# A change to a kernel

A Trainium2 kernel in raw Bass. Each change is traced through the code before it is run; then its result is given, and at the end why.

## The inputs

From the reference program:

~~~python
D_MODEL = 1024
BATCH = 1
SEQ = 512
DEPTH = 2
DEC_BATCH = 8
DEC_SEQ = 1
PAST_LEN = 2048
PAGE_SIZE = 128
N_A_LAYERS = DEPTH // 2
N_B_LAYERS = DEPTH - N_A_LAYERS
SSM_GROUP = 16
SSM_GROUPS = D_MODEL // SSM_GROUP
SSM_STATE = 64
DT_MIN = 0.001
DT_MAX = 0.1
N_HEADS = 16
QK_NOPE = 64
QK_ROPE = 32
V_HEAD = 64
Q_LORA = 512
KV_LORA = 256
ROPE_THETA = 10000.0
Q_BLOCK = 128
SM_SCALE = 1.0 / math.sqrt(QK_NOPE + QK_ROPE)
NEG_INF = -1e30
PEER_HEADS = 8
N_KEYS = 128
N_EXPERTS = N_KEYS * N_KEYS
PEER_D_KEY = 256
PEER_TOPK = 16
PEER_TOKEN_BLOCK = 128
EPS = 1e-6
kernel_name = "yoco_s5_mla_peer_adaln_step"
~~~

The reference program's inputs, by name, type and shape:

~~~text
x_prompt: float32 [1, 512, 1024]
x_sample: float32 [8, 1, 1024]
state_ssm_re: float32 [1, 8, 64, 64]
state_ssm_im: float32 [1, 8, 64, 64]
cache_kv_latent: float32 [160, 128, 256]
cache_k_rope: float32 [160, 128, 32]
page_table: int32 [8, 16]
c_prompt: float32 [1, 1024]
c_sample: float32 [8, 1024]
w_mod: float32 [2, 1024, 6144]
b_mod: float32 [2, 6144]
g_norm: float32 [2, 2, 1024]
ssm_a_re: float32 [1, 64, 64]
ssm_a_im: float32 [1, 64, 64]
ssm_log_dt: float32 [1, 64]
ssm_b_re: float32 [1, 64, 64, 16]
ssm_b_im: float32 [1, 64, 64, 16]
ssm_c_re: float32 [1, 64, 16, 64]
ssm_c_im: float32 [1, 64, 16, 64]
ssm_d: float32 [1, 1024]
ssm_w_glu: float32 [1, 1024, 2048]
w_mod_kv: float32 [1024, 2048]
b_mod_kv: float32 [2048]
g_kv_norm: float32 [1024]
w_dkv: float32 [1024, 256]
g_ckv: float32 [256]
w_kr: float32 [1024, 32]
w_ukv: float32 [256, 16, 128]
w_dq: float32 [1, 1024, 512]
g_cq: float32 [1, 512]
w_uq: float32 [1, 512, 1536]
w_o: float32 [1, 1024, 1024]
peer_w_q: float32 [2, 1024, 2048]
peer_keys: float32 [2, 8, 2, 128, 128]
peer_u: float32 [2, 16384, 1024]
peer_v: float32 [2, 16384, 1024]
w_mod_final: float32 [1024, 2048]
b_mod_final: float32 [2048]
g_final: float32 [1024]
~~~

## The kernel

This version passes the check below. Parts that the changes do not touch are left out, as marked.

~~~python
from contextlib import ExitStack
import numpy as np
import concourse.bass as bass
from concourse import mybir
F32 = mybir.dt.float32
I32 = mybir.dt.int32
U32 = mybir.dt.uint32
ALU = mybir.AluOpType
ACT = mybir.ActivationFunctionType
AX = mybir.AxisListType
P = 128
D = 1024
KD = D // P
SEQ = 512
NTILE = SEQ // P
NB = 8
NC9 = 1 + NB
EPS = 1e-6
G = 64
GP = 16
# ... lines 21 to 32 left out
NH = 16
NOPE = 64
ROPE = 32
QKD = NOPE + ROPE
VH = 64
QL = 512
KVL = 256
# ... lines 40 to 47 left out
def program(nc, a):
    with ExitStack() as ctx:
# ... lines 50 to 55 left out
        psum = ctx.enter_context(nc.psum_tensor("psum", [P, 8, 512], F32))
        def at(off, n, p0=0, p1=P):
            assert off + n <= ARENA, (off, n)
            return arena[p0:p1, off:off + n]
# ... lines 60 to 70 left out
        IDENT = o; o += P
# ... lines 72 to 76 left out
        STAT = o; o += 64
# ... lines 78 to 105 left out
        ident = at(IDENT, P)
# ... lines 107 to 145 left out
        stat = at(STAT, 64)
# ... lines 147 to 237 left out
        XT = o; o += 2 * D
# ... lines 239 to 242 left out
        PMOD = o; o += 6 * D
# ... lines 244 to 255 left out
        DOTS = LAMT
        IDXP = DOTS + 4 * P
        assert IDXP + 2 * P <= R32_END
        FMOD = o; o += 2 * D
        FG = o; o += D
        HSP = o; o += D
# ... lines 262 to 296 left out
        def sums_read(t):
            return sum(8 if k % 5 < 4 else 1 for k in range(t + 1))
# ... lines 299 to 328 left out
        s_yr = sem("peer_sum_read")
        s_xn = sem("peer_out_ready")
# ... lines 331 to 336 left out
            return PH if t % 5 < 4 else PH // 4
        def slots_of(t):
            return P if t % 5 < 4 else SGRP
        def slot_no(t, m):
            layer, b = divmod(t, 5)
            return layer * (NTILE * P + SGRP) + b * P + m
        ATTENTION_STEPS = [("asq", 0), ("amean", 1), ("aroot", 1), ("anorm", 2, 3), ("aturn", 4, 5),
                           ("acopy", 5, 6), ("adkv", 6, 7), ("adq", 8, 9, 10, 11), ("alsq", 9, 13),
# ... lines 345 to 362 stand in the diff
                extra[m0 + 7].append(("turn", t, 0))
                extra[m0 + 8].append(("turn", t, 1))
                extra[m0 + 9].append(("turned", t))
                if t % 5 == 4:
                    for k in range(KD):
                        extra[m0 + 11 + k].append(("squery", t, k))
                    for m, what in enumerate(("squeried", "sturn", "sturned", "sscore", "sscored")):
                        extra[m0 + 20 + 2 * m].append((what, t))
                    return
                for m in range(4):
                    for q in range(4):
                        extra[m0 + 11 + 5 * m + q].append(("query", t, m, q))
                    wait = 0 if t == t0 and m == 0 else 1
                    extra[m0 + 15 + wait + 5 * m].append(("queried", t, m))
                    extra[m0 + 15 + 3 * wait + 5 * m].append(("score", t, m))
                    extra[m0 + 15 + 5 * wait + 5 * m].append(("scored", t, m))
# ... lines 379 to 385 left out
            for b in range(5):
                t = t0 + b
                extra = [[] for _ in range(slots_of(t))]
                if b == 0:
                    for m, steps in enumerate(first[ahead:36]):
                        extra[m // 3 if layer else m // 5] += steps
                    for h in range(1, PH):
                        for part in range(6):
                            m = 6 * (h - 1) + part
                            m = 1 + m if layer or m < 6 else 7 + int(1.5 * (m - 6))
                            extra[m].append(("top", t0, h, part))
                        if h in (1, 3, 7):
                            h0 = {1: 1, 3: 2, 7: 4}[h]
                            extra[m].append(("shift", t0, h0, h + 1))
                            extra[m + 1].append(("exps", t0, h0, h + 1))
                            extra[m + 2].append(("gates", t0, h0, h + 1))
                    if layer == 0:
                        for u in range(4, len(UNITS)):
                            m = 4 * (u - 3) - 3
                            for piece in range(4):
                                extra[m + piece].append(("glu", u, piece))
                            extra[m + 4].append(("gate", u))
                            extra[m + 5].append(("gsum", u))
                        extra[100].append(("smods",))
                if t == 1:
                    for m in range(12):
                        extra[1 + int(1.3 * m)].append(("top", t, 6 + m // 6, m % 6))
                    extra[16].append(("shift", t, 6, 8))
                    extra[17].append(("exps", t, 6, 8))
# ... lines 415 to 422 stand in the diff
                if b < 4:
                    at_ = 58 if t == 0 else 40 if b == 0 else 10
                    prep(t + 1, extra, at_)
                    at_ += 22 if b < 3 else 30
                    gap = 1.25 if t == 0 else 1.3 if b == 0 else 1.5 if b == 3 else 1.75
                    heads = 6 if t == 0 else heads_of(t + 1)
                    for m in range(6 * heads):
                        extra[at_ + int(gap * m)].append(("top", t + 1, *divmod(m, 6)))
                    at_ += int(gap * 6 * heads)
                    extra[at_].append(("shift", t + 1, 0, heads))
                    extra[at_ + 1].append(("exps", t + 1, 0, heads))
                    extra[at_ + 2].append(("gates", t + 1, 0, heads))
                if layer == 0 and b >= 3:
                    for m in range(slots_of(t)):
                        extra[m] += beside[P * (b - 3) + m]
                for m in range(slots_of(t)):
                    plan += extra[m] + [("slot", t, m)]
            plan += [("out", t0 + 4, 0), ("added", t0 + 4)]
            if layer == 0:
                for steps in beside[P + SGRP:]:
# ... lines 443 to 455 left out
        KVC = KVL + ROPE
        o = FIXED_END
        WDKV = o; o += KD * KVC
        WDQ = o; o += KD * QL
        WUQ = o; o += (QL // P) * NH * QKD
        MMOD = o; o += 4 * D
        CSN = o; o += 5 * ROPE
        MASK = o; o += P
        SMASK = o; o += NB * NB
        SUB = o; o += 1 + NB
        GCKV = o; o += KVL
        GCQ = o; o += QL
# ... lines 468 to 471 left out
        QTM = o; o += NH * SEQ
# ... lines 473 to 478 left out
        CKVT = HTR
        KRT = CKVT + 2 * (SEQ + NB)
        o = KRT + SEQ + NB
        assert o <= PMOD
# ... lines 483 to 485 left out
        PP = o; o += 2 * SEQ
        PTT = o; o += 2 * SEQ
        OO = o; o += D
        OTT = o; o += D
        QTS = LAMT
        QLT = QTS + NH * NB
        SUMS = QLT + 2 * NB * 32
        assert SUMS + 32 <= R32_END
        CK0 = o; o += KVL * 16
        ROWK = KVL * 16
        ROWR = ROPE * 16
        CK = [CK0, QTM, QTM + ROWK + ROWR]
        AXB = FMOD
        MQ = AXB + D
        MCQ = MQ + NH * QKD
        assert MCQ + QL <= HSP
        KVR = [HSP + D + KVC, HSP + D]
        assert o <= KVR[0] and KVR[0] + KVC <= ARENA
        AMH = [PMOD, PMOD + D]
        AMHT = [PMOD + 3 * D, PMOD + 4 * D]
# ... lines 506 to 511 stand in the diff
        KRS = QTM + 2 * (ROWK + ROWR)
        PB = KRS + 2 * 512
        PTB = PB + 2 * 512
        ACC = PTB + 2 * 512
        assert ACC + NB * KVL <= WV
        KTS = KT
        assert KTS + 2 * 2 * PAST <= WO
        QRZ = PP
# ... lines 520 to 530 left out
        assert o <= PTT + 2 * SEQ
        wdkv = at(WDKV, KD * KVC).rearrange("p (k n) -> p k n", k=KD)
        wdq = at(WDQ, KD * QL).rearrange("p (k n) -> p k n", k=KD)
        wuq = at(WUQ, (QL // P) * NH * QKD).rearrange("p (k n) -> p k n", k=QL // P)
        kt_ = at(KT, NH * SEQ).rearrange("p (h t) -> p h t", h=NH)
        wo = at(WO, KD * D).rearrange("p (k n) -> p k n", k=KD)
        qtm = at(QTM, NH * SEQ).rearrange("p (h t) -> p h t", h=NH)
        qts = at(QTS, NH * NB).rearrange("p (h b) -> p h b", h=NH)
        qlt = at(QLT, 2 * NB * 32).rearrange("p (c b h) -> p c b h", c=2, b=NB)
        vv = at(VV, NTILE * NH * VH).rearrange("p (i n) -> p i n", i=NTILE)
        wkt = at(WKT, NH * KVL, 0, NOPE).rearrange("p (h c) -> p h c", h=NH)
        wk = at(WK, 2 * NH * NOPE).rearrange("p (c n) -> p c n", c=2)
        wv = at(WV, 2 * NH * VH).rearrange("p (c n) -> p c n", c=2)
        ckvt = at(CKVT, 2 * (SEQ + NB)).rearrange("p (c t) -> p c t", c=2)
        csn = at(CSN, 5 * ROPE).rearrange("p (i k m) -> p i k m", i=5, k=2)
        kts = [at(KTS + i * 2 * PAST, 2 * PAST).rearrange("p (c t) -> p c t", c=2) for i in range(2)]
        krs = [at(KRS + i * 512, 512) for i in range(2)]
        pb = [at(PB + i * 512, 512) for i in range(2)]
        ptb = [at(PTB + i * 512, 512) for i in range(2)]
        acc = at(ACC, NB * KVL).rearrange("p (b c) -> p b c", b=NB)
# ... lines 551 to 556 stand in the diff
        s_mm1 = sem("attention_mods_loaded")
        s_mmr = sem("attention_mods_ready")
        s_hin = sem("attention_inputs_ready")
        s_tx = sem("attention_inputs_transposed")
        s_txc = sem("attention_input_transposes_copied")
        s_pr = sem("latent_products")
        s_tl = sem("latents_transposed")
        s_tlc = sem("latent_transposes_copied")
        s_lsq = sem("latent_squares_ready")
        s_lmn = sem("latent_means_ready")
        s_lrt = sem("latent_roots_ready")
        s_kvr = sem("latents_ready")
        s_kvs = [sem(f"latents_stored{i}") for i in range(2)]
        s_qsp = sem("head_queries_spilled")
        s_q = sem("head_query_products")
        s_qc = sem("head_queries_copied")
        s_qr = sem("head_queries_rotated")
        s_tqh = sem("head_queries_transposed")
        s_tqhc = sem("head_transposes_copied")
# ... lines 576 to 617 left out
        def out_no(t):
            return t + 1 if t < 5 else 5 + 2 * (t - 5) + 1
        block = ctx.enter_context(nc.Block())
        @block.sync
        def _(sp):
# ... lines 623 to 690 left out
            sp.dma_start(at(PMOD, 2 * D), mod_dram[0:1, 3 * D:5 * D].partition_broadcast(P)).then_inc(s_pmod, 16)
# ... lines 692 to 708 left out
            def glu_beside_experts():
# ... lines 710 to 720 left out
                sp.dma_start(at(PMOD + 3 * D, 3 * D, 0, NB), mod_dram[1:NC9, 3 * D:6 * D]).then_inc(s_pmod, 16)
                sp.wait_ge(s_out, 32 + 48)
                sp.dma_start(at(HSP, D, 0, NB), a["g_norm"][1:2, :].partition_broadcast(NB)).then_inc(s_pmod, 16)
            def peer_loads(layer):
# ... lines 725 to 727 left out
                sp.dma_start(at(PMOD + 3 * D, 3 * D, 0, NB), mod_dram[1:NC9, c0:c0 + 3 * D]).then_inc(s_pmod, 16)
# ... lines 729 to 740 left out
            def peer_tiles(layer, x_in, xs_in, x_out, xs_out):
                stage = f"peer{layer}"
                def load(t):
                    b = t % 5
                    if t % 5 >= 2:
                        sp.wait_ge(s_xn, out_no(t - 2))
                    src = x_in[P * b:P * (b + 1)] if b < 4 else xs_in
                    sp.dma_start(at(XT + (t % 2) * D, D, 0, rows_of(t)), src).then_inc(s_rld[t % 2], 16)
                def store(t):
                    b = t % 5
                    sp.wait_ge(s_xn, out_no(t) + layer)
                    dst = x_out[P * b:P * (b + 1)] if b < 4 else xs_out
# ... lines 753 to 801 left out
            def mod_rows(rows, done):
                r = slice(0, 1) if rows == P else slice(1, NC9)
                for m, c0 in ((0, 12 * D), (2, 6 * D)):
                    src = mod_dram[r, c0:c0 + 2 * D]
                    sp.dma_start(at((MMOD if rows == P else SMOD) + m * D, 2 * D, 0, rows),
                                 src.partition_broadcast(P) if rows == P else src).then_inc(done, 16)
            def gains(rows):
                for m, src in enumerate((a["g_kv_norm"], a["g_norm"][2:3, :])):
                    sp.dma_start(at(AMHT[m] if rows == P else SGAIN + m * D, D, 0, rows),
                                 src.partition_broadcast(rows)).then_inc(s_mm1, 16)
            def rows_in(j):
                sp.wait_ge(s_rst[j % 2], row_no(STORES, "peer0", j))
                sp.dma_start(at(AXB, D), x2_dram[P * j:P * (j + 1)]).then_inc(s_rld[j % 2], 16)
            def latent_store(j):
                sp.wait_ge(s_kvr, 2 * j + 1)
                kvr = at(KVR[j % 2], KVC, 0, rows5(j))
                kd, rd = ((a["out_kv_p"][P * j:P * (j + 1)], a["out_kr_p"][P * j:P * (j + 1)]) if j < 4
                          else (a["out_kv_s"], a["out_kr_s"]))
                sp.dma_start(kd, kvr[:, 0:KVL]).then_inc(s_kvs[j % 2], 16)
                sp.dma_start(rd, kvr[:, KVL:KVC]).then_inc(s_kvs[j % 2], 16)
            def queries_spill(j):
                sp.wait_ge(s_tqhc, j + 1)
                sp.dma_start(q_dram[:, j], qstg[0:QKD]).then_inc(s_qsp, 16)
            def attention_weights():
# ... lines 826 to 830 left out
                for dst, src in ((CSN, "rope_mask"), (WDKV, "w_dkv"), (WDQ, "w_dq"), (WUQ, "w_uq")):
                    n_ = a[src].shape[1]
                    sp.dma_start(at(dst, n_), a[src]).then_inc(s_mw, 16)
                sp.dma_start(at(SUB + 1, NB).bitcast(I32), a["pages"]).then_inc(s_mw, 16)
                sp.dma_start(at(GCKV, KVL), a["g_ckv"].partition_broadcast(P)).then_inc(s_mw, 16)
                sp.dma_start(at(GCQ, QL), a["g_cq"].partition_broadcast(P)).then_inc(s_mw, 16)
# ... lines 837 to 852 left out
            def attention_sync():
# ... lines 854 to 856 left out
                sp.wait_ge(s_qsp, 48)
                for j in range(NTILE - 1):
                    sp.dma_start(qtm[0:QKD, :, P * j:P * (j + 1)], q_dram[:, j]).then_inc(s_lw, 16)
# ... lines 860 to 862 left out
                for dst, src, rows in ((WK, "w_k", P), (WV, "w_v", P), (WKT, "w_kt", NOPE)):
                    n_ = a[src].shape[1]
                    sp.dma_start(at(dst, n_, 0, rows), a[src]).then_inc(s_lw, 16)
                latent_store(4)
                sp.wait_ge(s_tqh, 5)
                sp.wait_ge(s_tlc, 10)
# ... lines 869 to 890 left out
            def attention_store(j):
                sp.wait_ge(s_x3, j + 1)
                dst = x3_dram[P * j:P * (j + 1)] if j < 4 else x3s_dram
                sp.dma_start(dst, at(MX + (j % 2) * D, D, 0, rows5(j))).then_inc(s_rst[j % 2], 16)
# ... lines 895 to 899 left out
        def _(pool):
            n = [0]
            def link(ins):
                n[0] += 1
                ins.then_inc(pool_step, 1)
                pool.wait_ge(pool_step, n[0])
            pool.memset(ones, 1.0).then_inc(s_const, 1)
            pool.wait_ge(s_tabs, 1)
            shape = [P, G, GP]
# ... lines 909 to 945 left out
            def attention_pool():
                pool.wait_ge(s_tqh, 5)
                pool.wait_ge(s_tlc, 10)
                pool.tensor_copy(kt_[NOPE:QKD], at(KRT, SEQ, NOPE, QKD).unsqueeze(1).to_broadcast([ROPE, NH, SEQ])
                                 ).then_inc(s_ktr, 1)
                rows = at(SUB + 1, NB).bitcast(I32)
# ... lines 952 to 974 left out
        def _(act):
            n = [0]
            def link(ins):
                n[0] += 1
                ins.then_inc(act_step, 1)
                act.wait_ge(act_step, n[0])
# ... lines 981 to 987 left out
            act.activation(small[7], small[6], ACT.Sin, scale=-1.0, bias=stat[:, 60:61]).then_inc(s_sin, 1)
# ... lines 989 to 1007 left out
            act.activation(at(MINB, D, 0, NB), at(TMP + D, D, 0, NB), ACT.Square,
                           accum_out=stat[0:NB, 4:5]).then_inc(s_sq, 1)
            act.wait_ge(s_ms, 1)
            act.activation(stat[:, 8:13], stat[:, 8:13], ACT.Sqrt).then_inc(s_rt, 1)
# ... lines 1012 to 1036 left out
            for gp in range(2):
                act.activation(hxv[0:64, gp], hpv[64 * gp:64 * gp + 64, 0], ACT.Copy).then_inc(s_hx, 1)
# ... lines 1039 to 1046 left out
            for j in (0, 2):
                act.wait_ge(s_zt, j + 1)
                act.activation(ztv[:, j], psum[:, 2 * j:2 * j + 2, :].rearrange(
                    "p b (k s c) -> p (b k) s c", k=4, s=2), ACT.Copy).then_inc(s_zc, 1)
# ... lines 1051 to 1058 left out
            act.activation(zts, psum[:, 6, 0:KD * NB].rearrange("p (k t) -> p k t", k=KD), ACT.Copy).then_inc(s_zc, 1)
            def peer_squares(t):
# ... lines 1061 to 1067 left out
                act.activation(psum[0:R, 4:6, :].rearrange("p b n -> p (b n)"), at(XT + (t % 2) * D, D, 0, R), ACT.Square,
                               accum_out=stat[0:R, t % 2:t % 2 + 1]).then_inc(s_sq, 1)
# ... lines 1070 to 1074 left out
            def peer_turned(t):
# ... lines 1076 to 1079 left out
                act.activation(htr[:, :, 0:R], psum[:, 4:6, :].rearrange("p b (k t) -> p (b k) t", k=4)[:, :, 0:R],
                               ACT.Copy).then_inc(s_ptc, 1)
            def peer_queried(t, m):
# ... lines 1083 to 1086 left out
                act.activation(qt[m % 2][:, :, 0:R],
                               psum[:, 4 + m % 2, :].rearrange("p (h t) -> p h t", h=4)[:, :, 0:R],
                               ACT.Copy).then_inc(s_pqc, 1)
            def peer_scored(t, m):
# ... lines 1091 to 1094 left out
                act.activation(ssb[0:R, 4 * m:4 * m + 4, :].rearrange("p h n -> p (h n)"),
                               psum[0:R, 6 + m % 2, :], ACT.Copy).then_inc(s_psc, 1)
            def sample_queried(t):
                act.wait_ge(s_pq, 4 * t + 2)
                act.wait_ge(s_ps, 4 * t)
                act.activation(at(QT, 512), psum[:, 4, :], ACT.Copy).then_inc(s_pqc, 2)
            def sample_turned(t):
                act.wait_ge(s_pq, 4 * t + 4)
                act.activation(at(QT + 512, 512), psum[:, 5, :], ACT.Copy).then_inc(s_pqc, 2)
# ... lines 1104 to 1113 left out
            def expert_weight(t, m):
# ... lines 1115 to 1128 left out
                act.activation(wcol, col, ACT.Copy, scale=gate_).then_inc(s_gl, 1)
                act.wait_ge(s_gl, 2 * n_ + 2)
                if t % 5 < 4:
                    act.activation(diag[:, n_ % RING, :], eye32, ACT.Copy, scale=wcol).then_inc(s_dg, 1)
                else:
                    act.activation(diag[:, n_ % RING, 0:NB], sel8, ACT.Copy, scale=wcol).then_inc(s_dg, 1)
            def final_squares(t):
                j, R = t - 5, rows_of(t)
                act.wait_ge(s_xn, out_no(t))
                act.activation(psum[0:R, 4:6, :].rearrange("p b n -> p (b n)"), at(HT + (t % 2) * D, D, 0, R), ACT.Square,
                               accum_out=stat[0:R, 40 + j:41 + j]).then_inc(s_sq, 1)
            def final_roots(t):
                j, R = t - 5, rows_of(t)
                act.wait_ge(s_ms, norm_no("final", j))
                act.activation(stat[0:R, 45 + j:46 + j], stat[0:R, 45 + j:46 + j], ACT.Sqrt).then_inc(s_rt, 1)
            def peer_act(layer):
                for what, *which in PLAN[layer]:
# ... lines 1146 to 1175 left out
                    elif what == "acopy":
                        input_copies(*which)
                    elif what == "alsq":
                        latent_squares(*which)
                    elif what == "alroot":
                        latent_roots(*which)
                    elif what == "alcopy":
                        latent_copies(*which)
                    elif what == "aqcopy":
                        query_copies(*which)
                    elif what == "ahcopy":
                        head_copies(*which)
            def rows_at(j):
                return at(AXB, D) if j < 3 else at(HT + D, D) if j == 3 else at(HT, D, 0, NB)
            def input_squares(j, _):
                R = rows5(j)
                if j < 3:
                    act.wait_ge(s_rld[j % 2], row_no(LOADS, "attention", j))
                else:
                    act.wait_ge(s_xn, out_no(j))
                if j == 0:
                    act.wait_ge(s_mmr, 1)
                if j < 3:
                    if j:
# ... lines 1200 to 1207 stand in the diff
                act.wait_ge(s_ms, norm_no("attention", j))
                act.activation(stat[0:R, 17:18], stat[0:R, 17:18], ACT.Sqrt).then_inc(s_rt, 1)
# ... lines 1210 to 1235 stand in the diff
                    link(act.activation(ckvt[:, :, cols], psum[:, 6, 0:2 * P].rearrange(
                        "p (c t) -> p c t", c=2)[:, :, 0:R], ACT.Copy))
                    act.activation(at(KRT + P * j, R, NOPE, QKD), psum[NOPE:QKD, 6, 2 * P:2 * P + R], ACT.Copy
                                   ).then_inc(s_tlc, 1)
                else:
                    if j == 0:
                        act.wait_ge(s_g, exp_no(4, 0))
                    else:
                        act.wait_ge(s_q, j)
                    act.activation(at(MCQT, QL).rearrange("p (k t) -> p k t", k=4)[:, :, 0:R],
                                   psum[:, 7, :].rearrange("p (k t) -> p k t", k=4)[:, :, 0:R], ACT.Copy
                                   ).then_inc(s_tlc, 1)
# ... lines 1248 to 1253 stand in the diff
                R = rows5(j)
                act.wait_ge(s_tqh, j + 1)
                if j == 0:
                    act.wait_ge(s_idx, 8 * 5)
                elif j < 3:
                    act.wait_ge(s_qsp, 16 * j)
# ... lines 1260 to 1266 stand in the diff
                act.wait_ge(s_ql, 1)
                act.wait_ge(s_qz, 1)
                act.activation(qlt[:, :, :, 0:NH].rearrange("p c b h -> p c h b"),
                               psum[:, 5, 0:2 * NH * NB].rearrange("p (c h b) -> p c h b", c=2, h=NH), ACT.Copy
                               ).then_inc(s_qlc, 1)
                for h in range(0, NH, 2):
                    act.wait_ge(s_ktp, h // 2 + 1)
                    act.activation(kt_[0:NOPE, h, :], psum[0:NOPE, h // 2 % 4, :], ACT.Copy).then_inc(s_kta, 1)
                for n_ in range(NTILE * NH):
# ... lines 1276 to 1280 left out
                    act.activation(at(PP + (n_ % 2) * SEQ, w), psum[:, n_ % 2, 0:w], ACT.Exp, scale=SM_SCALE,
                                   bias=stat[:, 32 + n_ % 2:33 + n_ % 2], accum_out=at(SUMS + n_ % 16, 1)
# ... lines 1283 to 1288 left out
                for b in range(NB):
# ... lines 1290 to 1292 left out
                    act.activation(pb[b % 2], psum[:, 4 + b % 2, :], ACT.Exp, scale=SM_SCALE,
                                   bias=at(NM + b, 1), accum_out=at(LSUM + b, 1)).then_inc(s_ce, 1)
# ... lines 1295 to 1298 left out
                    act.activation(acc[:, b, :], psum[:, 7, 0:KVL], ACT.Copy).then_inc(s_col, 1)
# ... lines 1300 to 1308 left out
            def cache_copy(b, n_):
# ... lines 1310 to 1315 left out
                dst = kts[b % 2][:, n_ % 2, 512 * (n_ // 2):512 * (n_ // 2 + 1)] if n_ < 8 else krs[b % 2]
                act.activation(dst, psum[:, group % 4, :], ACT.Copy).then_inc(s_cta, 1)
# ... lines 1318 to 1321 left out
        def _(dve):
            n = [0]
            def link(ins):
                n[0] += 1
                ins.then_inc(vec, 1)
                dve.wait_ge(vec, n[0])
# ... lines 1328 to 1334 left out
            def stt(out, x, s, y, op0, op1):
                link(dve.scalar_tensor_tensor(out=out, in0=x, scalar=s, in1=y, op0=op0, op1=op1))
# ... lines 1337 to 1385 left out
            shape = [P, G, GP]
# ... lines 1387 to 1419 left out
            for gp in range(2):
                rows = slice(64 * gp, 64 * gp + 64)
# ... lines 1422 to 1425 left out
            dve.tensor_scalar(stat[:, 61:62], stat[:, 60:61], 1.0, None, ALU.mult).then_inc(s_clr, 1)
# ... lines 1427 to 1433 left out
            dve.tensor_scalar(stat[:, 8:13], stat[:, 0:5], 1.0 / D, EPS, ALU.mult, ALU.add).then_inc(s_ms, 1)
# ... lines 1435 to 1453 left out
            for r in range(NR):
# ... lines 1455 to 1457 left out
                for k in range(2):
                    for gp in range(2):
                        src = ps[64 * k:64 * k + 64, :, gp:4:2, :]
                        rows = slice(64 * gp, 64 * gp + 64)
# ... lines 1462 to 1494 left out
            dve.tensor_copy(stat[:, 61:62], stat[:, 60:61]).then_inc(s_scd, 1)
# ... lines 1496 to 1531 left out
            def glu_sum(u):
# ... lines 1533 to 1538 left out
                for c in quarters:
                    rows = slice(0, P) if j < 4 else slice(32 * c, 32 * c + NB)
# ... lines 1541 to 1585 left out
            def best16(chains, half):
# ... lines 1587 to 1589 left out
                for m, step in enumerate(steps[0:3] if half == 0 else steps[3:5]):
                    for c in chains:
# ... lines 1592 to 1594 left out
                        step(*c).then_inc(vec, 1)
# ... lines 1596 to 1658 left out
            def expert_dot(t, m):
# ... lines 1660 to 1666 left out
                dve.scalar_tensor_tensor(out=u, in0=u, scalar=1.0, in1=h, op0=ALU.mult, op1=ALU.mult,
                                         accum_out=at(DOTS + (t % 2) * 2 * P + m, 1)).then_inc(s_dots, 1)
            def peer_out(t, i):
# ... lines 1670 to 1672 left out
                for c in range(2):
                    r, cols = slice(32 * i, 32 * i + 32), 512 * c
                    if t % 5 < 4:
                        dve.tensor_tensor(at(HT + (t % 2) * D + cols, 512, r.start, r.stop), acc_of(t, i, c),
                                          at(PMOD + 2 * D + cols, 512, r.start, r.stop), ALU.mult).then_inc(s_yr, 1)
                if t % 5 == 4:
                    dve.tensor_tensor(at(HT + (t % 2) * D, D, 0, R), psum[64 * (t % 2):64 * (t % 2) + R, 0:2, :].rearrange("p b n -> p (b n)"),
                                      at(PMOD + 5 * D, D, 0, R), ALU.mult).then_inc(s_yr, 1)
            def peer_added(t):
                R = rows_of(t)
                y, x = at(HT + (t % 2) * D, D, 0, R), at(XT + (t % 2) * D, D, 0, R)
                dve.wait_ge(s_yr, sums_read(t))
                dve.tensor_tensor(y, y, x, ALU.add).then_inc(s_xn, 1)
# ... lines 1686 to 1708 left out
            def final_shifted(t):
                j, R = t - 5, rows_of(t)
                y = at(FOUT, D, 0, R)
                dve.tensor_tensor(y, y, at(FMOD if j < 4 else FMODS, D, 0, R), ALU.add).then_inc(s_xn, 1)
# ... lines 1713 to 1758 left out
            def rotate(x1, x2, cos, sin, shape):
                n_ = shape[1] * shape[2] if len(shape) == 3 else shape[1]
                t = [at(ROT + i * 256, n_, 0, shape[0]) for i in range(4)]
                if len(shape) == 3:
                    t = [v_.rearrange("p (h m) -> p h m", h=shape[1]) for v_ in t]
                both(*[dve.tensor_tensor(t_, x, y, ALU.mult)
                       for t_, x, y in zip(t, (x1, x2, x1, x2), (cos, sin, sin, cos))])
                return t
# ... lines 1767 to 1777 left out
            def input_means(j, _):
                R = rows5(j)
                dve.wait_ge(s_sq, norm_no("attention", j))
                dve.tensor_scalar(stat[0:R, 17:18], stat[0:R, 16:17], 1.0 / D, EPS, ALU.mult, ALU.add).then_inc(s_ms, 1)
            def input_norms(j, m):
                R = rows5(j)
                x = at(AXB, D) if j < 3 else at(HT + D, D) if j == 3 else at(HT, D, 0, NB)
                mods = MMOD if j < 4 else SMOD
                st = stat[0:R, 17:18]
# ... lines 1787 to 1800 stand in the diff
            def latents(j, part):
                R = rows5(j)
# ... lines 1803 to 1836 stand in the diff
                link(dve.tensor_copy(at(ROT, NB), pages.bitcast(I32)))
                dve.tensor_scalar(pages.bitcast(I32), at(ROT, NB), 8.0, at(SUB, 1), ALU.mult, ALU.add
                                  ).then_inc(s_pix, 1)
                dve.wait_ge(s_tqhc, 5)
                dve.memset(at(QLT, 2 * NB * 32), 0.0).then_inc(s_qz, 1)
                for h in range(1, NH, 2):
                    dve.wait_ge(s_ktp, h // 2 + 1)
                    dve.tensor_copy(kt_[0:NOPE, h, :], psum[NOPE:P, h // 2 % 4, :]).then_inc(s_ktv, 1)
# ... lines 1845 to 1849 left out
                for n_ in range(NTILE * NH + 1):
                    if n_ < NTILE * NH:
# ... lines 1852 to 1854 left out
                        nm = stat[:, 32 + n_ % 2:33 + n_ % 2]
# ... lines 1856 to 1859 left out
                    if n_ >= 1:
# ... lines 1861 to 1866 left out
                        dve.tensor_copy(at(PTT + (m % 2) * SEQ, w), psum[:, 2 + m % 2, 0:w]).then_inc(s_Tc, 1)
# ... lines 1868 to 1874 left out
                for j in range(4):
                    dve.tensor_copy(qrz[32 * j:32 * j + 32, :, j, 0:NH],
                                    qts[NOPE:QKD].rearrange("p h b -> p b h")).then_inc(s_rq, 1)
# ... lines 1878 to 1899 left out
            def cache_copy(b, n_):
# ... lines 1901 to 1906 left out
                dst = kts[b % 2][:, n_ % 2, 512 * (n_ // 2):512 * (n_ // 2 + 1)] if n_ < 8 else krs[b % 2]
                dve.tensor_copy(dst, psum[:, group % 4, :]).then_inc(s_ctv, 1)
            def new_scores():
                shape = [NB, NB, 32]
# ... lines 1911 to 1973 left out
        def _(pe):
# ... lines 1975 to 2149 left out
            def expert_value(t, m):
                R, n_ = rows_of(t), slot_no(t, m)
                r, last = n_ % RING, m == slots_of(t) - 1
                if m == 0 and t >= 2:
                    pe.wait_ge(s_yr, sums_read(t - 2))
                pe.wait_ge(s_dg, n_ + 1)
                if t % 5 < 4:
                    for c in range(2):
                        for i in range(4):
                            rows = slice(32 * i, 32 * i + 32)
                            ins = pe.matmul(acc_of(t, i, c), diag[rows, r, :],
                                            ring[r][rows, D + 512 * c:D + 512 * (c + 1)],
# ... lines 2162 to 2170 left out
            def peer_pe(layer):
                for what, *which in PLAN[layer]:
                    if what == "turn":
                        peer_turn(*which)
                    elif what == "glu":
                        glu_piece(*which)
                    elif what == "aturn":
                        input_transposes(*which)
                    elif what == "adkv":
                        latent_products(which[0], 0, which[1], 2)
                    elif what == "adq":
                        latent_products(which[0], 1, which[1], 4)
                    elif what == "alturn":
# ... lines 2184 to 2189 stand in the diff
                        peer_query(*which)
                    elif what == "score":
                        peer_score(*which)
                    elif what == "squery":
                        sample_query(*which)
                    elif what == "sturn":
                        sample_turn(*which)
                    elif what == "sscore":
                        sample_score(*which)
                    elif what == "slot":
                        expert_value(*which)
            def input_transposes(j, m):
# ... lines 2202 to 2210 stand in the diff
                                       h[:, P * k:P * (k + 1)], ident[0:R, 0:R])
                ins.then_inc(s_tx, 1)
            def latent_products(j, m, piece, pieces):
                R = rows5(j)
                w, n_ = ((wdkv, KVC), (wdq, QL))[m]
                if piece == 0:
                    if j == 0:
                        pe.wait_ge(s_mw, 144)
                    pe.wait_ge(s_txc, 2 * j + m + 1)
                for k in range(KD // pieces * piece, KD // pieces * (piece + 1)):
                    ins = pe.matmul(psum[0:R, 4 + m, 0:n_], mht[m][:, k, 0:R], w[:, k, :], start=(k == 0),
# ... lines 2222 to 2230 stand in the diff
                    for c in range(2):
                        pe.transpose(psum[:, 6, P * c:P * c + R], kvr[:, P * c:P * (c + 1)], ident[0:R, 0:R])
                    ins = pe.transpose(psum[0:QKD, 6, 2 * P:2 * P + R], kvr[:, KVC - QKD:KVC], ident[0:R, 0:R])
                else:
                    for k in range(QL // P):
                        ins = pe.transpose(psum[:, 7, P * k:P * k + R], at(MCQ + P * k, P, 0, R), ident[0:R, 0:R])
                ins.then_inc(s_tl, 1)
            def head_queries(j, piece):
                R = rows5(j)
                if piece == 0:
                    pe.wait_ge(s_tlc, 2 * j + 2)
                cqt = at(MCQT, QL).rearrange("p (k t) -> p k t", k=4)
                c = piece // 2
                for k in range(2 * (piece % 2), 2 * (piece % 2) + 2):
                    ins = pe.matmul(psum[0:R, 4 + c, :], cqt[:, k, 0:R], wuq[:, k, 512 * c:512 * (c + 1)],
                                    start=(k == 0), stop=(k == QL // P - 1))
                if piece == 5:
                    ins.then_inc(s_q, 1)
            def head_transposes(j, part):
                R = rows5(j)
                if part == 0:
                    pe.wait_ge(s_qr, j + 1)
                for h in range(8 * part, 8 * part + 8):
                    ins = pe.transpose(psum[0:QKD, 4 + h // 4, P * (h % 4):P * (h % 4) + R],
                                       at(MQ + QKD * h, QKD, 0, R), ident[0:R, 0:R])
                if part:
                    ins.then_inc(s_tqh, 1)
            def attention_pe():
                pe.wait_ge(s_lw, LATE_HEADS)
                pe.wait_ge(s_tqhc, 5)
# ... lines 2261 to 2265 left out
                pe.wait_ge(s_tlc, 10)
# ... lines 2267 to 2357 left out
                pe.transpose(psum[0:NB, 4, P:2 * P], at(LSUM, NB), ident).then_inc(s_mg, 1)
                pe.wait_ge(s_mg, 4)
                pe.transpose(psum[:, 5, 0:NB], at(EX, P, 0, NB), ident[0:NB, 0:NB]).then_inc(s_mg, 1)
# ... lines 2361 to 2376 left out
            def cache_turn(b, n_):
# ... lines 2378 to 2383 left out
                for j in range(4):
                    if n_ < 8:
                        rows = at(ck + (4 * (n_ // 2) + j) * KVL + P * (n_ % 2), P)
                    else:
                        rows = at(CKR[b % 3] + j * P, P)
# ... lines 2389 to 2427 left out
def host_inputs(i):
# ... lines 2429 to 2440 left out
    cols = [twice(i["ssm_a_re"][0].T), twice(i["ssm_a_im"][0].T), np.broadcast_to(i["ssm_log_dt"][0][None], (P, G))]
# ... lines 2442 to 2491 left out
    for n, shape in outs.items():
# ... lines 2493 to 2500 left out
~~~

## The check

Each version is built for the chip and then run in the instruction-level simulator with its race detector on. The run must end, and the outputs must be finite and agree with the reference within bounds. A version can fail by a data race, a semaphore race, a deadlock, NaN or inf, wrong values, a read of memory that it has not written, or a refusal by the build. The simulator fills memory that was never written with NaN and refuses most reads of bytes that still belong to an earlier tile. The race detector takes semaphore waits and drains, with what follows from them, as order. Queue order serves between TensorE's matmuls and transposes, except in the row-tile case below; on another engine it does not order a compute instruction's write after an earlier compute instruction's read, whatever the distance. It also counts as data races, when nothing orders them, two engines on one PSUM bank and 32-partition quadrant, reads included; two matmuls from different row tiles of one tiling mode into one bank and quadrant; and two Pool instructions in which different Q7 cores both read or both write the same 16 partitions, the cores being counted from each operand's start partition. A wait on an engine's compute instruction covers its earlier compute instructions. Most reads of SBUF or PSUM bytes last written under another tensor's name are refused, padding included.

## Change 1, to the kernel above

~~~diff
--- before.py
+++ after.py
@@ -345,18 +345,24 @@
                            ("almean", 14), ("alroot", 14), ("alat", 15, 16), ("alturn", 16, 17),
                            ("alcopy", 17, 18), ("auq", 19, 20, 21, 22, 23, 24), ("aqcopy", 25),
                            ("arot", 26, 27), ("ahturn", 28, 29), ("ahcopy", 30)]
+        SAMPLE_STEPS = [("asq", 0), ("amean", 0), ("aroot", 0), ("anorm", 2, 3), ("aturn", 3, 4), ("acopy", 4, 5),
+                        ("sadkq", 6), ("alsq", 8, 9), ("almean", 10), ("alroot", 10), ("alat", 11, 12),
+                        ("alturn", 13, 14), ("alcopy", 14, 15), ("sauq", 20), ("aqcopy", 21), ("arot", 22, 23),
+                        ("sahturn", 25), ("ahcopy", 26)]
         def peer_plan(layer):
             t0 = 5 * layer
             plan = []
             beside = [[] for _ in range(256)]
             if layer == 0:
                 beside[44].append(("amods", P, 1))
-                beside[145].insert(0, ("amods", NB, 2))
-                for j, m0 in enumerate((46, 73, 100, 134, 161)):
+                beside[138].append(("amods", NB, 2))
+                for j, m0 in enumerate((46, 73, 100, 132)):
                     for step, *ms in ATTENTION_STEPS:
-                        early = j == 4 and step in ("asq", "amean", "aroot", "anorm")
                         for i, m in enumerate(ms):
-                            beside[146 + m if early else m0 + m].append((step, j, i))
+                            beside[m0 + m].append((step, j, i))
+                for step, *ms in SAMPLE_STEPS:
+                    for i, m in enumerate(ms):
+                        beside[138 + m].append((step, 4, i))
             def prep(t, extra, m0):
                 for m, what in enumerate(("squares", "means", "roots", "norm", "shifted")):
                     extra[m0 + m].append((what, t))
@@ -415,8 +421,8 @@
                     extra[18].append(("gates", t, 6, 8))
                 if b:
                     for i in range(4):
-                        extra[1 + i].append(("out", t - 1, i))
-                    extra[5].append(("added", t - 1))
+                        extra[1 + i // 2 if t == 4 else 1 + i].append(("out", t - 1, i))
+                    extra[3 if t == 4 else 5].append(("added", t - 1))
                     if layer:
                         for m, what in enumerate(("fsquares", "fmeans", "froots", "final", "shifted_out")):
                             extra[min(6 + m, slots_of(t) - 1)].append((what, t - 1))
@@ -506,6 +512,14 @@
         MCQT = CAND
         ROT = MODB
         QSTG = SSB
+        SMH = [HSP, AXB]
+        SMHT = KRT + SEQ + NB
+        SCQT = SMHT + 2 * KD * NB
+        assert SCQT + QL // P * NB <= PMOD
+        SMQ = QSTG
+        SMCQ = QSTG + QL
+        SJUNK = QSTG + 2 * QL
+        HG = NH // 4
         SMOD = RINGP + 4 * 2 * D
         SGAIN = RINGP
         CKR = [MHT + D, CK[1] + ROWK, CK[2] + ROWK]
@@ -551,6 +565,8 @@
         qrz = at(QRZ, NB * P).rearrange("p (b j h) -> p b j h", b=NB, j=4)
         olt = at(OLT, 2 * NH * NB).rearrange("p (c h b) -> p c h b", c=2, h=NH)
         mht = [at(AMHT[i], D).rearrange("p (k t) -> p k t", k=KD) for i in range(2)]
+        smht = at(SMHT, 2 * KD * NB).rearrange("p (m k t) -> p m k t", m=2, k=KD)
+        scqt = at(SCQT, QL // P * NB).rearrange("p (k t) -> p k t", k=QL // P)
         qstg = at(QSTG, NH * P).rearrange("p (h t) -> p h t", h=NH)
         q_dram = nc.dram_tensor("head_queries", (QKD, NTILE - 1, NH, P), F32, kind="Internal").ap()
         s_mw = sem("attention_weights_loaded")
@@ -1200,8 +1216,8 @@
                         act.wait_ge(s_pr, 2 * j)
                     junk = at(AMHT[0], D)
                 else:
-                    act.wait_ge(s_xn, out_no(3))
-                    junk = at(XT + D, D, 0, R)
+                    act.wait_ge(s_qsp, 48)
+                    junk = at(SJUNK, D, 0, R)
                 act.activation(junk, rows_at(j), ACT.Square, accum_out=stat[0:R, 16:17]).then_inc(s_sq, 1)
             def input_roots(j, _):
                 R = rows5(j)
@@ -1210,26 +1226,46 @@
             def input_copies(j, m):
                 R = rows5(j)
                 act.wait_ge(s_tx, 2 * j + m + 1)
+                if j == 4:
+                    act.activation(smht[:, m], psum[:, 3 * m, 0:KD * NB].rearrange(
+                        "p (k t) -> p k t", k=KD), ACT.Copy).then_inc(s_txc, 1)
+                    return
                 if j:
                     act.wait_ge(s_pr, 2 * (j - 1) + m + 1)
                 act.activation(mht[m][:, :, 0:R], psum[:, 4 + 2 * m:6 + 2 * m, :].rearrange(
                     "p b (k t) -> p (b k) t", k=4)[:, :, 0:R], ACT.Copy).then_inc(s_txc, 1)
             def latent_squares(j, m):
                 R = rows5(j)
-                act.wait_ge(s_pr, 2 * j + m + 1)
+                act.wait_ge(s_pr, 2 * j + (m + 1 if j < 4 else 2))
+                n_ = (KVL, QL)[m]
+                if j == 4:
+                    rows = slice(32 * m, 32 * m + NB)
+                    act.activation(at(SJUNK + 512 * m, n_, rows.start, rows.stop), psum[rows, 1, 0:n_], ACT.Square,
+                                   accum_out=stat[rows, 18 + m:19 + m]).then_inc(s_lsq, 1)
+                    return
                 if j:
                     act.wait_ge(s_tqh, j)
-                n_ = (KVL, QL)[m]
                 act.activation(at(MQ + 512 * m, n_, 0, R), psum[0:R, 4 + m, 0:n_], ACT.Square,
                                accum_out=stat[0:R, 18 + m:19 + m]).then_inc(s_lsq, 1)
             def latent_roots(j, _):
                 R = rows5(j)
                 act.wait_ge(s_lmn, j + 1)
+                R = P if j == 4 else R
                 act.activation(stat[0:R, 20:22], stat[0:R, 20:22], ACT.Sqrt).then_inc(s_lrt, 1)
             def latent_copies(j, m):
                 R = rows5(j)
                 cols = slice(P * j, P * j + R)
                 act.wait_ge(s_tl, 2 * j + m + 1)
+                if j == 4 and m:
+                    act.activation(scqt, psum[:, 3, 0:QL // P * NB].rearrange("p (k t) -> p k t", k=QL // P),
+                                   ACT.Copy).then_inc(s_tlc, 1)
+                    return
+                if j == 4:
+                    link(act.activation(ckvt[:, :, cols], psum[:, 2, 0:2 * NB].rearrange("p (c t) -> p c t", c=2),
+                                        ACT.Copy))
+                    act.activation(at(KRT + P * j, R, NOPE, QKD), psum[NOPE:QKD, 2, 2 * NB:3 * NB], ACT.Copy
+                                   ).then_inc(s_tlc, 1)
+                    return
                 if m == 0:
                     if j == 0:
                         act.wait_ge(s_ps, 20)
@@ -1248,6 +1284,9 @@
             def query_copies(j, _):
                 R = rows5(j)
                 act.wait_ge(s_q, j + 1)
+                if j == 4:
+                    act.activation(at(SMQ, HG * QKD), psum[:, 3, 0:HG * QKD], ACT.Copy).then_inc(s_qc, 1)
+                    return
                 act.activation(at(MQ, NH * QKD, 0, R), psum[0:R, 4:7, :].rearrange("p b n -> p (b n)"), ACT.Copy
                                ).then_inc(s_qc, 1)
             def head_copies(j, _):
@@ -1260,7 +1299,12 @@
                 else:
                     act.wait_ge(s_xn, 5)
                     act.wait_ge(s_mmr, 2)
-                dst = qstg[0:QKD] if j < 3 else qtm[0:QKD, :, P * j:P * (j + 1)] if j == 3 else qts[0:QKD]
+                if j == 4:
+                    act.activation(qts[0:QKD].rearrange("p (g h) b -> p g h b", g=4),
+                                   psum[0:QKD, 0, :].rearrange("p (h g t) -> p g h t", h=HG, g=4)[:, :, :, 0:NB],
+                                   ACT.Copy).then_inc(s_tqhc, 1)
+                    return
+                dst = qstg[0:QKD] if j < 3 else qtm[0:QKD, :, P * j:P * (j + 1)]
                 act.activation(dst, psum[0:QKD, 4:8, :].rearrange("p b (h t) -> p (b h) t", h=4)[:, :, 0:R],
                                ACT.Copy).then_inc(s_tqhc, 1)
             def attention_act():
@@ -1787,14 +1831,17 @@
                 if m == 0:
                     dve.wait_ge(s_rt, norm_no("attention", j))
                     link(dve.reciprocal(st, st))
-                if j:
+                if 0 < j < 4:
                     dve.wait_ge(s_tx, 2 * (j - 1) + m + 1)
-                h = at(AMH[m], D, 0, R)
+                if j == 4:
+                    dve.wait_ge(s_yr, sums_read(4))
+                h = at((AMH if j < 4 else SMH)[m], D, 0, R)
                 stt(h, x, st, at(mods + (2 * m + 1) * D, D, 0, R), ALU.mult, ALU.mult)
                 dve.tensor_tensor(h, h, at(mods + 2 * m * D, D, 0, R), ALU.add).then_inc(s_hin, 1)
             def latent_means(j, _):
                 R = rows5(j)
                 dve.wait_ge(s_lsq, 2 * j + 2)
+                R = P if j == 4 else R
                 link(dve.tensor_scalar(stat[0:R, 20:21], stat[0:R, 18:19], 1.0 / KVL, EPS, ALU.mult, ALU.add))
                 dve.tensor_scalar(stat[0:R, 21:22], stat[0:R, 19:20], 1.0 / QL, EPS, ALU.mult, ALU.add
                                   ).then_inc(s_lmn, 1)
@@ -1803,34 +1850,39 @@
                 m_ = ROPE // 2
                 if part == 0:
                     dve.wait_ge(s_lrt, j + 1)
-                    link(dve.reciprocal(stat[0:R, 20:22], stat[0:R, 20:22]))
+                    all_ = P if j == 4 else R
+                    link(dve.reciprocal(stat[0:all_, 20:22], stat[0:all_, 20:22]))
                     kvr = at(KVR[j % 2], KVC, 0, R)
+                    kv = psum[0:R, 4 if j < 4 else 1, 0:KVC]
                     if j >= 2:
                         dve.wait_ge(s_kvs[j % 2], 32 * (j // 2))
                         dve.wait_ge(s_tl, 2 * (j - 2) + 1)
-                    stt(kvr[:, 0:KVL], psum[0:R, 4, 0:KVL], stat[0:R, 20:21], at(GCKV, KVL, 0, R), ALU.mult, ALU.mult)
-                    t = rotate(psum[0:R, 4, KVL:KVL + m_], psum[0:R, 4, KVL + m_:KVC], csn[0:R, j, 0], csn[0:R, j, 1],
-                               [R, m_])
+                    stt(kvr[:, 0:KVL], kv[:, 0:KVL], stat[0:R, 20:21], at(GCKV, KVL, 0, R), ALU.mult, ALU.mult)
+                    t = rotate(kv[:, KVL:KVL + m_], kv[:, KVL + m_:KVC], csn[0:R, j, 0], csn[0:R, j, 1], [R, m_])
                     tt(kvr[:, KVL:KVL + m_], t[0], t[1], ALU.subtract)
                     dve.tensor_tensor(kvr[:, KVL + m_:KVC], t[2], t[3], ALU.add).then_inc(s_kvr, 1)
                     dve.wait_ge(s_kvr, 2 * j + 1)
                 else:
-                    dve.scalar_tensor_tensor(out=at(MCQ, QL, 0, R), in0=psum[0:R, 5, 0:QL], scalar=stat[0:R, 21:22],
-                                             in1=at(GCQ, QL, 0, R), op0=ALU.mult, op1=ALU.mult).then_inc(s_kvr, 1)
+                    p0, p1 = (0, R) if j < 4 else (32, 32 + NB)
+                    dve.scalar_tensor_tensor(out=at(MCQ if j < 4 else SMCQ, QL, p0, p1),
+                                             in0=psum[p0:p1, 5 if j < 4 else 1, 0:QL], scalar=stat[p0:p1, 21:22],
+                                             in1=at(GCQ, QL, p0, p1), op0=ALU.mult, op1=ALU.mult).then_inc(s_kvr, 1)
                     dve.wait_ge(s_kvr, 2 * j + 2)
             def head_rotations(j, part):
                 R, m_ = rows5(j), ROPE // 2
-                q3 = at(MQ, NH * QKD, 0, R).rearrange("p (h n) -> p h n", h=NH)
+                R, heads = (R, NH) if j < 4 else (P, HG)
+                q3 = at(MQ if j < 4 else SMQ, heads * QKD, 0, R).rearrange("p (h n) -> p h n", h=heads)
                 x1, x2 = q3[:, :, NOPE:NOPE + m_], q3[:, :, NOPE + m_:QKD]
-                shape = [R, NH, m_]
+                shape = [R, heads, m_]
                 if part == 0:
                     dve.wait_ge(s_qc, j + 1)
                     cos, sin = (csn[0:R, j, i].unsqueeze(1).to_broadcast(shape) for i in range(2))
                     rotate(x1, x2, cos, sin, shape)
                 else:
-                    t = [at(ROT + i * 256, NH * m_, 0, R).rearrange("p (h m) -> p h m", h=NH) for i in range(4)]
+                    t = [at(ROT + i * 256, heads * m_, 0, R).rearrange("p (h m) -> p h m", h=heads) for i in range(4)]
                     tt(x1, t[0], t[1], ALU.subtract)
                     dve.tensor_tensor(x2, t[2], t[3], ALU.add).then_inc(s_qr, 1)
+                    dve.wait_ge(s_qr, j + 1)
             def attention_dve():
                 dve.wait_ge(s_mw, 144)
                 pages = at(SUB + 1, NB)
@@ -2184,6 +2236,12 @@
                         latent_transposes(*which)
                     elif what == "auq":
                         head_queries(*which)
+                    elif what == "sadkq":
+                        sample_latent_products()
+                    elif what == "sauq":
+                        sample_head_queries()
+                    elif what == "sahturn":
+                        sample_head_transposes()
                     elif what == "ahturn":
                         head_transposes(*which)
                     elif what == "query":
@@ -2202,9 +2260,15 @@
                 R = rows5(j)
                 if j == 0:
                     pe.wait_ge(s_psc, 20)
-                elif m == 0:
+                elif m == 0 and j < 4:
                     pe.wait_ge(s_tqhc, j)
                 pe.wait_ge(s_hin, 2 * j + m + 1)
+                if j == 4:
+                    for k in range(KD):
+                        ins = pe.transpose(psum[:, 3 * m, NB * k:NB * (k + 1)],
+                                           at(SMH[m] + P * k, P, 0, NB), ident[0:NB, 0:NB])
+                    ins.then_inc(s_tx, 1)
+                    return
                 h = at(AMH[m], D, 0, R)
                 for k in range(KD):
                     ins = pe.transpose(psum[:, 4 + 2 * m + k // 4, P * (k % 4):P * (k % 4) + R],
@@ -2222,9 +2286,42 @@
                                     stop=(k == KD - 1))
                 if piece == pieces - 1:
                     ins.then_inc(s_pr, 1)
+            def sample_latent_products():
+                pe.wait_ge(s_txc, 10)
+                for k in range(KD):
+                    pe.matmul(psum[0:NB, 1, 0:KVC], smht[:, 0, k, :], wdkv[:, k, :], start=(k == 0),
+                              stop=(k == KD - 1))
+                    ins = pe.matmul(psum[32:32 + NB, 1, 0:QL], smht[:, 1, k, :], wdq[:, k, :], start=(k == 0),
+                                    stop=(k == KD - 1))
+                ins.then_inc(s_pr, 2)
+            def sample_head_queries():
+                pe.wait_ge(s_tlc, 10)
+                for k in range(QL // P):
+                    for g in range(4):
+                        ins = pe.matmul(psum[32 * g:32 * g + NB, 3, 0:HG * QKD], scqt[:, k, :],
+                                        wuq[:, k, HG * QKD * g:HG * QKD * (g + 1)], start=(k == 0),
+                                        stop=(k == QL // P - 1))
+                ins.then_inc(s_q, 1)
+            def sample_head_transposes():
+                pe.wait_ge(s_qr, 5)
+                for h in range(HG):
+                    ins = pe.transpose(psum[0:QKD, 0, P * h:P * (h + 1)], at(SMQ + QKD * h, QKD), ident)
+                ins.then_inc(s_tqh, 1)
             def latent_transposes(j, m):
                 R = rows5(j)
                 pe.wait_ge(s_kvr, 2 * j + m + 1)
+                if j == 4:
+                    kvr = at(KVR[0], KVC, 0, NB)
+                    if m == 0:
+                        for c in range(2):
+                            pe.transpose(psum[:, 2, NB * c:NB * (c + 1)], kvr[:, P * c:P * (c + 1)], ident[0:NB, 0:NB])
+                        ins = pe.transpose(psum[0:QKD, 2, 2 * NB:3 * NB], kvr[:, KVC - QKD:KVC], ident[0:NB, 0:NB])
+                    else:
+                        for k in range(QL // P):
+                            ins = pe.transpose(psum[:, 3, NB * k:NB * (k + 1)],
+                                               at(SMCQ + P * k, P, 32, 32 + NB), ident[32:32 + NB, 32:32 + NB])
+                    ins.then_inc(s_tl, 1)
+                    return
                 if m == 0:
                     pe.wait_ge(s_txc, 2 * j + 2)
                     kvr = at(KVR[j % 2], KVC, 0, R)
~~~

### Trace

1. The hunks in order.
- Plan: a new SAMPLE_STEPS list for j=4 based at beside[138]; `amods NB` moves 145→138; the base of j=3 moves 134→132.
- "out"/"added" of tile 3, placed in t=4, go to extra[1], [1], [2], [2] and [3].
- New addresses: SMH=[HSP, AXB], SMHT and SCQT after KRT, and SMQ, SMCQ, SJUNK inside QSTG.
- New views smht and scqt.
- ACT: squares of j=3 and j=4 behind `s_qsp` and into SJUNK; j=4 branches in copies, latent squares, roots, latent copies, query copies and head copies, with their PSUM reads on banks 0-3.
- DVE: norms to SMH behind `s_yr`; means, latents and rotations at other rows; a trailing wait on `s_qr`.
- PE: three dispatch names, three new functions, and j=4 branches in the two transposes.

2. Order in the plan. j=3 now falls at asq 132, anorm 134/135, aturn 136/137, acopy 137/138, adq 140-143, alsq 141/145, almean and alroot 146, alat 147/148, alturn 148/149, alcopy 149/150, auq 151-156, aqcopy 157, arot 158/159, ahturn 160/161, ahcopy 162. j=4 falls at asq 138, anorm 140/141, aturn 141/142, acopy 142/143, sadkq 144, alsq 146/147, almean and alroot 148, alat 149/150, alturn 151/152, alcopy 152/153, sauq 158, aqcopy 159, arot 160/161, sahturn 163, ahcopy 164. Every shared counter is bumped by j=3 before j=4. s_pr, for example, is 8 after 143, and sadkq adds 2 to make the 10 that alsq awaits.

3. Could DVE wait on itself for ever? `dve.wait_ge(s_yr, sums_read(4))` needs 4*8+1=33, and the last increment is DVE's own ("out", 4, 0), placed after the slots of t=4. anorm is at beside[140], so P+SGRP must not exceed 138 (asq sits there and awaits s_xn 5). SGRP is not printed. The old plan had asq of j=4 at 146, so SGRP is at most 18. Eight tokens by 8 heads by 16 experts over 128 partitions give 8 slots, and `min(6 + m, slots_of(t) - 1)` only makes sense for so few. With 8, the tail starts at 136, so out and added precede 138.

4. Is x of j=3 ready at 132? "added" of tile 3 is extra[3], slot 131, and ACT awaits `s_xn` at out_no(3)=4. That holds. The outs at extra[1] and [2] need tile 3's last value matmul, whose dots and weights come earlier in the plan.

5. asq of j=4 writes SJUNK, which is QSTG+1024..2048. `act.wait_ge(s_qsp, 48)` covers the three DMA reads of qstg; the third spill awaits s_tqhc 3, from ahcopy of j=2 at 130, earlier on ACT. The SP lines around the spills are left out. s_xn 5 is still awaited by the retained `else` line.

6. The SMH writes. HSP held the sample peer rows, and the readers on DVE precede the s_yr 33 wait, which covers earlier DVE instructions. AXB was last read for j=2, by ACT before its s_sq and then by DVE's own norms at 102 and 103. MQ starts at AXB+D and KVR at HSP+D, so neither overlaps.

7. Banks 0 and 3 for aturn. The expert accumulators there are read before s_yr 33; DVE then raises s_hin, and PE awaits 9 and 10. ACT copies [128,8,8] out of each bank into smht after s_tx 9 and 10. That address lies past KRT and below PMOD by assertion; its former owner's line is left out. Earlier ACT work already waited for `s_ps` 20.

8. Bank 1. sadkq awaits s_txc 10, then alternates output rows 0:8 and 32:40. Does one group's start clear the other's bits? The Trainium skill's PSUM page says first_mm clears only the quadrants written, so groups in quadrants 0 and 1 stay apart. Both use all 128 rows as K, so no row tiles differ.

9. Row tiles in bank 3. aturn reads partitions 0:8 (row tile 0), and the latent transposes read SMCQ at 32:40 with ident[32:40,32:40] (row tile 1), both writing all 128 partitions of bank 3. Queue order does not serve across different row tiles of one tiling mode into one bank and quadrant. Between them PE took `pe.wait_ge(s_txc, 10)`, and that ACT copy awaited s_tx 10, so the first transposes are complete. sauq into the same bank awaits s_tlc 10, and the copies before it are done.

10. stat. alsq of j=4 overwrites column 18, rows 0:8. DVE's almean of j=3 read it before s_lmn 4, which ACT awaited in alroot of j=3, earlier in the same slot 146. almean then runs over 128 rows: column 18 rows 8:128, and column 19 outside 32:40, still hold j=3's finite sums. DVE's alat of j=3 finishes with a wait on s_kvr 8 before columns 20 and 21 are rewritten. Row 32+b reads column 21 of its own partition, so the scalar, PSUM and GCQ operands are all in quadrant 1.

11. Latents. KVR[0] is guarded by s_kvs 64 and s_tl 5 as for j=2's successor. The kv transposes go to bank 2 columns 0:24; rows 64:96 of columns 16:24 are the rotated key, matching `psum[NOPE:QKD, 2, 2 * NB:3 * NB]`. ckvt columns 512:520 fit SEQ+NB.

12. Head queries. Group g writes rows 32g..32g+7 with columns 384g of wuq, i.e. heads 4g..4g+3, k outer and four quadrants. aqcopy reads all 128 rows of bank 3, columns 0:384. Are rows 8:32 of each quadrant unwritten? Which banks acc_of names is left out, but the tiles' [128,1024] sums fill whole 32-row blocks, and the sample's rows `64 * (t % 2)` in banks 0:2 suggest the tiles of two parities fill banks 0-3. Stale finite sums are then read, not NaN.

13. Rotation now uses csn[0:128, 4]. Rows 32, 64 and 96 onward need the sample's cosine. All samples sit at position 2048, so a host table broadcast over 128 rows would serve; one filled only in rows 0:8 would spoil heads 4 to 15. host_inputs is unchanged and left out, so this stays open. The four products are awaited in `both`, and the new `dve.wait_ge(s_qr, j + 1)` frees ROT for the next user.

14. sahturn awaits s_qr 5 and writes four [96,128] blocks, 512 columns of bank 0, whose earlier reader released s_txc. The copy takes (h g t) with t 0:8 into head 4g+h, the right order. attention_pe awaits s_tqhc 5, which follows every reader of banks 0-3.

15. Forecast: no certain fault appears. The riskiest new access is the row-tile-1 transpose into bank 3, closed by `pe.wait_ge(s_txc, 10)`. What remains are the unprinted cosine rows (wrong values) and SGRP (deadlock). A pass is expected.

Verdict before the run: it passes the check (chance of passing: 75 in 100).

### Result

The version passed the check.

## Why change 1 passed

A near version failed with a data race:

~~~text
PsumBankConflict: PSUM bank conflict (core 0): PE WRITE(psum) and the earlier Activation READ(psum) both use PSUM bank 0, partitions 0-31, and nothing orders them: the earlier instruction is Activation instruction #1877 and engine PE is only synchronized with Activation instructions through #1875.
Prior Instruction I-8456 : ACT Activation wait:S[attention_inputs_transposed]>=9 out=[dt.float32@arena_set+38504:[[53200, 128], [1, 64]]] in=[dt.float32@psum_set:[[4096, 128], [1, 64]], 0, 1, 0] func=ActivationFunctionType.Copy  update:S[attention_input_transposes_copied]++1
[cut]
~~~

From that version to this one:

~~~diff
--- before.py
+++ after.py
@@ -1228,5 +1228,5 @@
                 act.wait_ge(s_tx, 2 * j + m + 1)
                 if j == 4:
-                    act.activation(smht[:, m], psum[:, 0, 64 * m:64 * m + KD * NB].rearrange(
+                    act.activation(smht[:, m], psum[:, 3 * m, 0:KD * NB].rearrange(
                         "p (k t) -> p k t", k=KD), ACT.Copy).then_inc(s_txc, 1)
                     return
@@ -1258,5 +1258,5 @@
                 act.wait_ge(s_tl, 2 * j + m + 1)
                 if j == 4 and m:
-                    act.activation(scqt, psum[:, 2, 64:64 + QL // P * NB].rearrange("p (k t) -> p k t", k=QL // P),
+                    act.activation(scqt, psum[:, 3, 0:QL // P * NB].rearrange("p (k t) -> p k t", k=QL // P),
                                    ACT.Copy).then_inc(s_tlc, 1)
                     return
@@ -1883,4 +1883,5 @@
                     tt(x1, t[0], t[1], ALU.subtract)
                     dve.tensor_tensor(x2, t[2], t[3], ALU.add).then_inc(s_qr, 1)
+                    dve.wait_ge(s_qr, j + 1)
             def attention_dve():
                 dve.wait_ge(s_mw, 144)
@@ -2265,5 +2266,5 @@
                 if j == 4:
                     for k in range(KD):
-                        ins = pe.transpose(psum[:, 0, 64 * m + NB * k:64 * m + NB * (k + 1)],
+                        ins = pe.transpose(psum[:, 3 * m, NB * k:NB * (k + 1)],
                                            at(SMH[m] + P * k, P, 0, NB), ident[0:NB, 0:NB])
                     ins.then_inc(s_tx, 1)
@@ -2318,5 +2319,5 @@
                     else:
                         for k in range(QL // P):
-                            ins = pe.transpose(psum[:, 2, 64 + NB * k:64 + NB * (k + 1)],
+                            ins = pe.transpose(psum[:, 3, NB * k:NB * (k + 1)],
                                                at(SMCQ + P * k, P, 32, 32 + NB), ident[32:32 + NB, 32:32 + NB])
                     ins.then_inc(s_tl, 1)
~~~

The tightest place is the sample's input transposes. In the plan, `aturn` m=0 and m=1 fall at 141 and 142 and the `acopy` steps at 142 and 143. PE therefore issues the m=1 transposes without waiting for ACT's copy of m=0; its only wait there is `s_hin`. What keeps this right is `psum[:, 3 * m, NB * k:NB * (k + 1)]`: m=0 uses bank 0 and m=1 uses bank 3. The next writers of those banks come after `pe.wait_ge(s_txc, 10)`.

The near version put both in bank 0, m=1 at columns `64 * m`. The message names an ACT Copy waiting for `attention_inputs_transposed` >= 9 (the m=0 copy) and a PE write to bank 0, partitions 0-31. PE's instruction is not named, but it is likely an m=1 transpose. Different columns do not help: both the check and the Trainium skill's PSUM page count bank and quadrant, not address.

The latent transposes had the same shape in bank 2, with a row-tile clash between operands at partitions 0 and 32 as well. `psum[:, 3, ...]` separates them; that clash was not run alone. The added `dve.wait_ge(s_qr, j + 1)` orders j=3's reads of `ROT` at 159 before j=4's writes at 160; its absence was likewise not run alone.

On a chip. No chip run of this version is shown, and a pass in the simulator leaves that open.

The trace in hindsight. The forecast was right. Steps 7 and 9 carried it: bank 0 and bank 3 for `aturn`, and `pe.wait_ge(s_txc, 10)` before bank 3 is reused. The gap is that no step asked whether ACT's m=0 copy overlaps PE's m=1 transposes, the risk that the split into banks 0 and 3 closes; step 15 ranked the row-tile reuse of bank 3 first instead. Step 13 did name the `s_qr` wait's use for `ROT`.

Steps 3 (SGRP), 4 (order of tile 3's dots), 6 (readers of HSP), 12 (`acc_of`) and 13 (`both`, cosine rows) rested on left-out lines. The pass settles the deadlock, NaN and cosine doubts in the simulator.

To carry over. When small PE outputs are packed and their copies pipelined, check that PE's next write goes to another PSUM bank or quadrant, or waits for the earlier copy; disjoint columns of one bank do not separate engines.
